# A change to a kernel

A Trainium2 kernel in Tile. Each change is traced through the code before it is run; then its result is given, and at the end why.

## The inputs

From the reference program:

~~~python
D_MODEL = 2048
BATCH = 1
SEQ = 128
DEPTH = 4
DEC_BATCH = 1
DEC_SEQ = 256
PAST_LEN = 128
GRID_W = 64
N_MIXERS = 3
HEAD_DIM = 128
EPS = 1e-6
NEG_INF = -1e30
ROPE_THETA = 10000.0
WIN_HEADS = D_MODEL // HEAD_DIM
WIN_KV_HEADS = WIN_HEADS // 4
WIN_WIDTH = WIN_HEADS * HEAD_DIM
WIN_KV_WIDTH = WIN_KV_HEADS * HEAD_DIM
WINDOW = 128
BLOCK = 128
NAT_HEADS = D_MODEL // HEAD_DIM
NAT_WIDTH = NAT_HEADS * HEAD_DIM
NAT_ROWS = 8
NAT_COLS = 16
NAT_QCOLS = 16
NAT_KCOLS = NAT_QCOLS + NAT_COLS
GMLP_WIDTH = 2 * D_MODEL
GMLP_GROUPS = 16
CHUNK = 128
kernel_name = 'hybrid_diffusion_prefix_step'
_drawn_inputs = setup_inputs
def setup_inputs(seed: int = 0) -> dict:
    key = jax.random.key(seed)
    ks = iter(jax.random.split(key, 32))
    nrm = lambda shape: jax.random.normal(next(ks), shape, jnp.float32)
    n_win, n_nat, n_gm = _n_of_kind(0), _n_of_kind(1), _n_of_kind(2)
    d = D_MODEL
    return {
        'x_prompt': nrm((BATCH, SEQ, d)),
        'x_sample': nrm((DEC_BATCH, DEC_SEQ, d)),
        'cache_win_k': nrm((DEC_BATCH, n_win, PAST_LEN, WIN_KV_HEADS, HEAD_DIM)),
        'cache_win_v': nrm((DEC_BATCH, n_win, PAST_LEN, WIN_KV_HEADS, HEAD_DIM)),
        'cache_nat_k': nrm((DEC_BATCH, n_nat, PAST_LEN, NAT_HEADS, HEAD_DIM)),
        'cache_nat_v': nrm((DEC_BATCH, n_nat, PAST_LEN, NAT_HEADS, HEAD_DIM)),
        'c': nrm((DEC_BATCH, d)),
        'c_ctx': nrm((d,)),
        'norm_g': 1.0 + 0.02 * nrm((DEPTH, d)),
        'w_ada': nrm((DEPTH, d, 3 * d)) * (0.2 * d ** -0.5),
        'b_ada': 0.02 * nrm((DEPTH, 3 * d)),
        'win_w_in': nrm((n_win, d, 2 * WIN_WIDTH + 2 * WIN_KV_WIDTH)) * d ** -0.5,
        'win_q_norm': 1.0 + 0.02 * nrm((n_win, HEAD_DIM)),
        'win_k_norm': 1.0 + 0.02 * nrm((n_win, HEAD_DIM)),
        'win_sink': nrm((n_win, WIN_HEADS)),
        'win_w_out': nrm((n_win, WIN_WIDTH, d)) * WIN_WIDTH ** -0.5,
        'nat_w_in': nrm((n_nat, d, 4 * NAT_WIDTH)) * d ** -0.5,
        'nat_q_norm': 1.0 + 0.02 * nrm((n_nat, HEAD_DIM)),
        'nat_k_norm': 1.0 + 0.02 * nrm((n_nat, HEAD_DIM)),
        'nat_rel_bias': 0.5 * nrm((n_nat, NAT_HEADS, 2 * NAT_ROWS - 1, 2 * NAT_COLS - 1)),
        'nat_w_out': nrm((n_nat, NAT_WIDTH, d)) * NAT_WIDTH ** -0.5,
        'gmlp_w_in': nrm((n_gm, d, 3 * GMLP_WIDTH)) * d ** -0.5,
        'gmlp_ln_g': 1.0 + 0.02 * nrm((n_gm, GMLP_WIDTH)),
        'gmlp_ln_b': 0.02 * nrm((n_gm, GMLP_WIDTH)),
        'gmlp_w_s': nrm((n_gm, GMLP_GROUPS, CHUNK, CHUNK)) * CHUNK ** -0.5,
        'gmlp_b_s': 1.0 + 0.02 * nrm((n_gm, GMLP_GROUPS, CHUNK)),
        'gmlp_w_out': nrm((n_gm, GMLP_WIDTH, d)) * GMLP_WIDTH ** -0.5,
    }
def setup_inputs(seed=0):
    import zlib
    import numpy as np
    out = dict(_drawn_inputs(seed))
    spreads = {}
    factors = {'cache_win_k': 8.0,
     'cache_win_v': 8.0,
     'cache_nat_k': 8.0,
     'cache_nat_v': 8.0,
     'norm_g': 2.816,
     'win_q_norm': 8.0,
     'win_k_norm': 2.699,
     'win_sink': 64.0,
     'win_w_out': 3.019,
     'nat_q_norm': 8.0,
     'nat_k_norm': 2.992,
     'nat_rel_bias': 8.0,
     'nat_w_out': 4.09,
     'gmlp_ln_g': 8.0,
     'gmlp_ln_b': 8.0,
     'gmlp_b_s': 8.0}
    for name, (base, spread) in spreads.items():
        noise = np.random.default_rng([zlib.crc32(name.encode()), seed]).standard_normal(out[name].shape)
        drawn = base * np.exp(spread * noise) if base else spread * noise
        out[name] = __import__('jax').numpy.asarray(drawn.astype(out[name].dtype))
    for name, factor in factors.items():
        out[name] = (out[name] * factor).astype(out[name].dtype)
    return out
~~~

## The kernel

This version passes the check below. Parts that the changes do not touch are left out, as marked.

~~~python
from itertools import chain
import concourse.bass as bass
import concourse.tile as tile
from concourse import mybir
from concourse.masks import make_identity
F32 = mybir.dt.float32
F32R = mybir.dt.float32r
BF16 = mybir.dt.bfloat16
AF = mybir.ActivationFunctionType
ALU = mybir.AluOpType
AX = mybir.AxisListType
P = 128
T = 384
D = 2048
EPS = 1e-6
NEG = -1e30
NR, NH, NL = 4, 3, 3
ADA_SLACK = 1.2
HEAD_GAP = (3, 4, 4, 3)
WO_AT = (5, 10)
MAIN_CP = (2, 3)
R_AT = (1, 3, 5, 6, 8, 9, 11, 12)
TAIL = 2
PE_ADA = {1: (4, 5, 6, 7), 2: (6, 7), 3: (6, 7)}
CUT = (4, 7, 10)
RD, PD = 5, 2
NPAIR, NXP = 9, 4
def _bcast(ap, axis, n):
    a = [list(x) for x in ap.ap]
    a.insert(axis, [0, n])
    return bass.AP(ap.tensor, ap.offset, a)
class _Eng:
    def __init__(self, rec, name):
        self._r, self._n = rec, name
    def __getattr__(self, op):
        def f(*a, **k):
            self._r.ops.append((self._n, op, a, k))
        return f
class Rec:
    def __init__(self, nc):
        self.real, self.ops = nc, []
        for e in ("tensor", "vector", "scalar", "gpsimd", "sync"):
            setattr(self, e, _Eng(self, e))
    def emit(self):
        for e, op, a, k in self.ops:
            getattr(getattr(self.real, e), op)(*a, **k)
class Net:
    def __init__(self, tc, pool, psum, dram, a):
        self.tc, self.nc, self.a = tc, Rec(tc.nc), a
        self.pe_t = self.dve_t = self.act_t = self.slot_t = 0.0
        self.lr = {}
        def t(name, cols, dt=F32):
            return pool.tile([P, cols], dt, name=name, tag=name)
        self.pool, self.seq = pool, 0
        self.hH, self.hL = t("hH", 16 * T, F32R), t("hL", 16 * T, F32R)
        self.pm, self.px = list(range(NPAIR)), []
        self.xt = [None] * NXP
        self.raw = [t(f"raw{i}", 1024) for i in range(NR)]
        self.H = [t(f"H{i}", 1024, F32R) for i in range(NH)]
        self.L = [t(f"L{i}", 1024, F32R) for i in range(NL)]
        self.araw = [None, None]
        self.cbc = t("cbc", 2048)
        self.qT = t("qT", 2 * T, F32R)
        self.aux = t("aux", 1536)
        self.junk = t("junk", 1024, BF16)
        self.ident = t("ident", P)
        self.identR = t("identR", P, F32R)
        self.ones = t("ones", P)
        self.mask = t("mask", 256, F32R)
        self.sel = t("sel", 4)
        self.spad = t("spad", 64)
        self.sT = t("sT", 32)
        self.normg = t("normg", 64)
        self.bada = t("bada", 192)
        self.sink = t("sink", 32)
        self.gk, self.gq = t("gk", P), t("gq", P)
        self.ada = [t(f"ada{i}", 96) for i in range(2)]
        self.accA = t("accA", 32)
        self.Av = [t(f"Av{i}", 32) for i in range(2)]
        self.st = [t(f"st{i}", 12) for i in range(6)]
        self.st_i = 0
        self.sm = [t(f"sm{i}", 24) for i in range(2)]
        self.cqs = [t(f"cq{i}", 12) for i in range(4)]
        self.c12 = t("c12", 12)
        self.bn = t("bn", 3 * 8 * 6)
        self.mv = t("mv", 6)
        self.bk = [psum.tile([P, 512], F32, name=f"bk{i}", tag=f"bk{i}") for i in range(8)]
        self.srow = dram.tile([2, D], F32, name="srow", tag="srow")
        self.xs = dram.tile([P, 16 * T], F32, name="xs", tag="xs")
        self.misc = []
        self.headq, self.heads, self.head_gap = [], [], 99
        self.heads_done = 0
        self.convq, self.conv_limit, self.conv_done, self.burst = [], 0, 0, 1
        self.ada_half, self.ada_wait, self.ada_hold = -1, 0, False
        self.units, self.uw, self.ua, self.ur, self.nd, self.pos = [], 0, 0, 0, 0, 0
        self.r_done = self.r_bank = None
    @staticmethod
    def _n(ap):
        n = 1
        for s in ap.shape[1:]:
            n *= s
        return n
    def dma(self, out, in_):
        self.nc.sync.dma_start(out, in_)
    def _v(self, cost):
        self.dve_t = max(self.dve_t, self.slot_t) + cost
    def mm(self, out, lhsT, rhs, start, stop, **kw):
        self.pe_t += max(self._n(rhs) * (4 if rhs.dtype == F32 else 1), 128) / 2400 + 0.003
        self.nc.tensor.matmul(out, lhsT, rhs, start=start, stop=stop, **kw)
    def mm3(self, out, aH, aL, bH, bL, start, stop):
        self.mm(out, aH, bH, start, False)
        self.mm(out, aH, bL, False, False)
        self.mm(out, aL, bH, False, stop)
    def trR(self, out, in_):
        self.pe_t += 0.057
        self.nc.tensor.transpose(out.bitcast(F32R), in_, self.identR)
    def vtt(self, out, in0, in1, op):
        self._v(self._n(out) / 960 + 0.07)
        self.nc.vector.tensor_tensor(out=out, in0=in0, in1=in1, op=op)
    def vts(self, out, in0, s1, s2, op0, op1=None):
        self._v(self._n(out) / 1920 + 0.13)
        if op1 is None:
            self.nc.vector.tensor_scalar(out=out, in0=in0, scalar1=s1, scalar2=None, op0=op0)
        else:
            self.nc.vector.tensor_scalar(out=out, in0=in0, scalar1=s1, scalar2=s2, op0=op0, op1=op1)
    def vstt(self, out, in0, s, in1, op0, op1):
        self._v(self._n(out) / 960 + 0.13)
        self.nc.vector.scalar_tensor_tensor(out=out, in0=in0, scalar=s, in1=in1, op0=op0, op1=op1)
    def vttr(self, out, in0, in1, op0, op1, scalar, acc):
        self._v(self._n(out) / 960 + 0.13)
        self.nc.vector.tensor_tensor_reduce(out=out, in0=in0, in1=in1, op0=op0, op1=op1, scale=1.0,
                                            scalar=scalar, accum_out=acc)
    def vcopy(self, out, in_):
        self._v(self._n(out) / 960 + 0.07)
        self.nc.vector.tensor_copy(out, in_)
    def vmax(self, out, in_):
        self._v(self._n(in_) / 960 + 0.07)
        self.nc.vector.tensor_reduce(out=out, in_=in_, op=ALU.max, axis=AX.X)
    def act(self, out, in_, f=AF.Copy, **kw):
        self.act_t = max(self.act_t, self.slot_t) + self._n(in_) / 1190 + (0.25 if kw else 0.1)
        self.nc.scalar.activation(out, in_, f, **kw)
    def ev(self, out, in_):
        if self.act_t <= self.dve_t:
            self.act(out, in_)
        else:
            self.vcopy(out, in_)
    def split(self, h, l, src):
        self.act(h, src)
        self.vtt(l, src, h.bitcast(F32), ALU.subtract)
    def pow(self, out, in_):
        n = self._n(out)
        self.nc.gpsimd.tensor_tensor(out=out, in0=in_, in1=self.c12[:, :n], op=ALU.pow)
    def new(self, tag, cols, dt=F32):
        self.seq += 1
        return self.pool.tile([P, cols], dt, name=f"{tag}_{self.seq}", tag=tag)
    def palloc(self, pref="m", dt=F32):
        for p in ((self.px, self.pm) if pref == "x" else (self.pm, self.px)):
            if p:
                i = p.pop(0)
                return i, self.new(f"pair{i}", 1536, dt)
        raise RuntimeError("no pair free")
    def prel(self, pr):
        i = pr[0]
        (self.pm if i < NPAIR else self.px).append(i)
    def scratch(self):
        a, b, c, d = (self.new(n, 896) for n in ("Pt", "PH", "PTH", "PLT"))
        self.S, self.rbc = d[:, :T], d[:, T:2 * T]
        self.sqs, self.diag = (b[:, :T], c[:, 512:896]), b[:, T:2 * T]
        self.htmp = [a[:, :T], a[:, T:2 * T], b[:, :T]]
        self.arow = c[:, :256]
    def xc(self, b):
        return self.xt[b // 4][:, b % 4 * T:(b % 4 + 1) * T]
    def stat(self):
        self.st_i = (self.st_i + 1) % len(self.st)
        return self.st[self.st_i]
    def gbank(self):
        self.g_i = (self.g_i + 1) % len(self.gl)
        if self.gl[self.g_i] == self.r_bank:
            self.g_i = (self.g_i + 1) % len(self.gl)
        return self.bk[self.gl[self.g_i]]
    def abank(self):
        self.a_i = (self.a_i + 1) % len(self.al)
        return self.bk[self.al[self.a_i]]
    def banks(self, g, a):
        self.gl, self.al, self.g_i, self.a_i = g, a, -1, -1
    def start_stream(self, units):
        self.units = units
        self.idx, cnt = [], {"w": 0, "a": 0}
        for k, _ in units:
            k = "a" if k == "a" else "w"
            self.idx.append(cnt[k])
            cnt[k] += 1
        self.at = {q: [i for i, (k, _) in enumerate(units) if k == q] for q in "war"}
        self.freed, self.a_used = [False] * cnt["w"], 0
        self.at_a, self.a_last = {}, {}
        self.prepped = 0
    def a_place(self, n):
        if n < 64:
            n = n % 12
            return (f"pair{n}", 1536) if n < 8 else (("araw0", "araw1", "ck", "cv")[n - 8], 1024)
        n %= 11
        return (f"pair{n}", 1536) if n < 9 else (("ck", "cv")[n - 9], 1024)
    def slot(self, i):
        return self.at_a[i][:, :1024] if self.units[i][0] == "a" else self.raw[self.idx[i] % NR]
    def dma_upto(self, n):
        while self.nd <= n and self.nd < len(self.units):
            k, m = self.units[self.nd][0], self.idx[self.nd]
            if k != "a" and m >= NR and not self.freed[m - NR]:
                break
            if k == "a":
                tag, cols = self.a_place(m)
                if self.a_last.get(tag, -1) >= self.a_used:
                    break
                self.a_last[tag] = m
                self.at_a[self.nd] = self.new(tag, cols)
            self.dma(self.slot(self.nd), self.units[self.nd][1])
            self.nd += 1
    def prep(self, upto):
        while self.prepped <= upto and self.prepped < len(self.at["w"]):
            j = self.at["w"][self.prepped]
            if self.nd <= j:
                self.dma_upto(j)
            if self.nd <= j:
                return
            w = self.prepped
            self.split(self.H[w % NH], self.L[w % NL], self.slot(j))
            self.lr[w] = self.dve_t
            self.freed[self.idx[j]] = True
            self.prepped += 1
    def ahead(self, w):
        ws = self.at["w"]
        self.dma_upto(ws[min(w + RD, len(ws) - 1)])
    def take(self, pd=PD):
        w = self.uw
        self.uw += 1
        self.pos = self.at["w"][w] + 1
        self.slot_t = self.pe_t
        self.ahead(w)
        self.prep(w + pd)
        assert self.prepped > w
        self.ahead(w)
        self.pe_t = max(self.pe_t, self.lr[w])
        return self.H[w % NH], self.L[w % NL]
    def take_raw(self, k):
        n = self.ua if k == "a" else self.ur
        i = self.at[k][n]
        self.ahead(self.prepped - 1)
        self.dma_upto(i)
        assert self.nd > i
        if k == "a":
            self.ua += 1
        else:
            self.ur += 1
        return i, self.slot(i)
    def raw_done(self, i):
        if self.units[i][0] == "a":
            self.a_used += 1
        else:
            self.freed[self.idx[i]] = True
    def bg(self):
        self.step_r()
        self.step_heads()
        if max(self.dve_t, self.act_t) < self.pe_t + 2:
            self.step_misc()
        self.step_conv()
        self.step_ada()
    def step_misc(self):
        for g in list(self.misc):
            try:
                next(g)
            except StopIteration:
                self.misc.remove(g)
    def spawn(self, g):
        try:
            next(g)
        except StopIteration:
            return
        self.misc.append(g)
    def step_heads(self):
        self.head_gap += 1
        for g in list(self.heads):
            try:
                next(g)
            except StopIteration:
                self.heads.remove(g)
                self.heads_done += 1
        if self.headq and self.head_gap >= HEAD_GAP[self.ada_layer] and self.headq[0][0]():
            g = self.headq.pop(0)[1]()
            next(g)
            self.heads.append(g)
            self.head_gap = 0
    def step_conv(self, burst=0):
        n, burst = 0, burst or self.burst
        while self.convq and n < burst and self.conv_done < self.conv_limit:
            ready, src = self.convq[0]
            if not ready():
                return
            self.convq.pop(0)
            c = self.conv_done % 16
            self.split(self.hH[:, c * T:(c + 1) * T], self.hL[:, c * T:(c + 1) * T], src())
            self.conv_done += 1
            n += 1
    def force(self, what, cond):
        n = 0
        while not cond():
            n += 1
            assert n < 400, what
            self.step_heads()
            self.step_misc()
            if what == "conv":
                self.step_conv(8)
    @staticmethod
    def dve_chunks(l):
        return 16 - 2 * len(PE_ADA[l]) - (2 * len(MAIN_CP) if l == 1 else 0)
    def ada_plan(self):
        self.aseq = []
        segs = [(0, 2)] + [(l, p) for l in (1, 2, 3) for p in range(3)]
        for s, (l, p) in enumerate(segs):
            if p == 2:
                nbs = [32 + c for c in range(16)]
            else:
                nbs = [part * 16 + c for c in range(8 * p, 8 * p + 8) for part in range(2) if c < self.dve_chunks(l)]
            for n, half in enumerate((0, 1) if s % 2 == 0 else (1, 0)):
                self.aseq += [(l, p, nb, i, half, n) for i, nb in enumerate(nbs)]
        self.ada_at = self.ada_dma = 0
    def ada_fetch(self):
        while self.ada_dma < min(self.ada_at + 2, len(self.aseq)):
            l, _, nb, _, half, _ = self.aseq[self.ada_dma]
            self.araw[self.ada_dma % 2] = self.new(f"araw{self.ada_dma % 2}", 1024)
            self.dma(self.araw[self.ada_dma % 2], self.a["w_adaT"][l, nb, half])
            self.ada_dma += 1
    def ada_one(self):
        l, p, nb, i, half, second = self.aseq[self.ada_at]
        if half != self.ada_half:
            self.ada_half = half
            for cond in range(2):
                self.dma(self.cbc[:, cond * 1024:(cond + 1) * 1024],
                         self.srow[cond:cond + 1, half * 1024:(half + 1) * 1024].to_broadcast([P, 1024]))
            self.ada_wait = 1
            return
        r = self.araw[self.ada_at % 2]
        for cond in range(2):
# ... lines 343 to 345 left out
            else:
                init, out = self.bada[:, l * 48 + nb:l * 48 + nb + 1], acc
            self.vttr(self.junk, r, self.cbc[:, cond * 1024:(cond + 1) * 1024], ALU.mult, ALU.add, init, out)
        self.ada_at += 1
    def step_ada(self):
        if self.ada_at >= len(self.aseq) or self.ada_hold:
            return
        self.ada_fetch()
        if self.ada_wait > 0:
            self.ada_wait -= 1
            return
        l, p = self.aseq[self.ada_at][:2]
        if l > self.ada_layer + 1 or (self.ada_layer == 0 and (l, p) == (1, 2)):
            return
        if self.dve_t + 2.4 <= self.pe_t + ADA_SLACK:
            self.ada_one()
    def ada_need(self, l, p):
        while self.ada_at < len(self.aseq) and self.aseq[self.ada_at][:2] <= (l, p):
            self.ada_fetch()
            self.ada_one()
    def mod(self, l, p, cond, c):
        col = cond * 48 + p * 16 + c
        return self.ada[l % 2][:, col:col + 1]
    def make_A(self, l, c0=0, n=16):
        ada = self.ada[l % 2].rearrange("p (c m) -> p c m", c=2)
        av = self.Av[l % 2].rearrange("p (c m) -> p c m", c=2)
        g = _bcast(self.normg[:, l * 16 + c0:l * 16 + c0 + n], 1, 2)
        self.vstt(av[:, :, c0:c0 + n], ada[:, :, 16 + c0:16 + c0 + n], 1.0, g, ALU.add, ALU.mult)
    def setup(self):
        nc, a = self.nc, self.a
        self.scratch()
        craw, th = self.arow[:, :32], self.arow[:, 32:64]
        self.dma(craw, a["cT"])
        for i in range(NXP):
            self.xt[i] = self.new(f"pair{NPAIR + i}", 1536)
            self.dma(self.xt[i], a["xT"][:, i * 1536:(i + 1) * 1536])
        self.dma_upto(10)
        nc.scalar.dma_start(self.sel, a["sel"])
        self.act(th, craw, AF.Tanh, scale=0.5)
        make_identity(nc.real, self.ident)
        nc.vector.memset(self.ones, 1.0)
        nc.vector.memset(self.c12, -0.5)
        self.vstt(th, th, 1.0, craw, ALU.add, ALU.mult)
        self.vts(self.sT, th, 0.5, None, ALU.mult)
        self.pad_s()
        nc.scalar.dma_start(self.normg, a["normg"])
        nc.scalar.dma_start(self.bada, a["bada"])
    def pad_s(self):
        self.nc.vector.memset(self.spad, 0.0)
        self.vcopy(self.spad.rearrange("p (k m) -> p k m", m=32)[:, :, 0:2],
                   self.sT[:, :4].rearrange("p (k m) -> p k m", m=2))
    def setup2(self, step):
        crow, rtmp = self.cbc, self.aux
        if step == 0:
            self.dma(crow[0:2, :], self.a["crow"])
            self.dma(self.sink, bass.AP(self.a["sink"].tensor, 0, [[0, P], [1, 32]]))
            self.act(self.identR, self.ident)
        elif step < 3:
            r = crow[0:2, (step - 1) * 1024:step * 1024]
            self.act(rtmp[0:2, :1024], r, AF.Tanh, scale=0.5)
            self.vstt(rtmp[0:2, :1024], rtmp[0:2, :1024], 1.0, r, ALU.add, ALU.mult)
            self.vts(r, rtmp[0:2, :1024], 0.5, None, ALU.mult)
        elif step == 3:
            self.dma(self.srow, crow[0:2, :])
    def ssq(self, b, last):
        if b == 0:
            self.act(self.S, self.xc(b), AF.Square)
        else:
            self.sq = self.sqs[b % 2]
            self.act(self.sq, self.xc(b), AF.Square)
            if not last:
                self.vtt(self.S, self.S, self.sq, ALU.add)
    def rstd1(self, bank):
        st, st2 = self.stat(), self.stat()
        for n, src in enumerate((self.S, self.sq)):
            for t in range(3):
                self.mm(bank[:, t:t + 1], src[:, t * P:(t + 1) * P], self.ones[:, 0:1], n + t == 0, n + t == 3,
                        skip_group_check=True)
        self.vts(st[:, :3], bank[:, :3], 1.0 / D, EPS, ALU.mult, ALU.add)
        self.pow(st2[:, :3], st[:, :3])
        self.rst = st2
    def rstd2(self, bank):
        for t in range(3):
            d = self.diag[:, t * P:(t + 1) * P]
            self.vts(d, self.ident, self.rst[:, t:t + 1], None, ALU.mult)
            self.mm(bank[:, t * P:(t + 1) * P], self.ones, d, t == 0, t == 2, skip_group_check=True)
        self.act(self.rbc, bank[:, :T])
        self.rbank = bank
    def h_step(self, l, c, p):
        if c is not None:
            tmp = self.htmp[c % 3]
            self.vtt(tmp, self.xc(c), self.rbc if c > 1 else self.rbank[:, :T], ALU.mult)
            av = self.Av[l % 2]
            parts = [(lo, hi, av[:, k * 16 + c:k * 16 + c + 1], self.mod(l, 0, k, c)) for k, lo, hi in ((0, 0, P), (1, P, T))]
            if c % 2 == 0:
                for lo, hi, s, b in parts:
                    self.vts(tmp[:, lo:hi], tmp[:, lo:hi], s, b, ALU.mult, ALU.add)
        if p is not None:
            h = self.hH[:, p * T:(p + 1) * T]
            self.act(h, self.htmp[p % 3])
        if c is not None and c % 2:
            for lo, hi, s, b in parts:
                self.act(tmp[:, lo:hi], tmp[:, lo:hi], AF.Identity, scale=s, bias=b)
        if p is not None:
            self.vtt(self.hL[:, p * T:(p + 1) * T], self.htmp[p % 3], h.bitcast(F32), ALU.subtract)
    def h_ahead(self, l, load=None):
        self.ada_hold = True
        def step(c):
            if c == 8 and self.dve_chunks(l) > 8:
                self.ada_need(l, 1)
                self.make_A(l, 8, self.dve_chunks(l) - 8)
            if c <= 16:
                self.h_step(l, c if c < 16 else None, c - 1 if c else None)
        for c in range(3):
            step(c)
        def pre(j):
            if j in (1, 3):
                self.outs(j // 2)
            if j == 3 and load:
                load()
            step(2 * j + 3)
            step(2 * j + 4)
            if j == 6:
                self.ada_hold = False
            if j == 7:
                self.px = list(range(NPAIR, NPAIR + NXP))
        return pre
    def a_unit(self, bank, H, L, c0, start, stop):
        for j in range(8):
            c = c0 + j
            hh, hl = self.hH[:, c * T:(c + 1) * T], self.hL[:, c * T:(c + 1) * T]
            w = slice(j * P, (j + 1) * P)
            self.mm(bank[:, :T], H[:, w], hh, start and j == 0, False)
            self.mm(bank[:, :T], H[:, w], hl, False, False)
            self.mm(bank[:, :T], L[:, w], hh, False, stop and j == 7)
    def b_unit(self, bk3, H, L, k):
        for j in range(2):
            c = 2 * k + j
            w = slice(j * 512, (j + 1) * 512)
            for t in range(3):
                o = c * T + t * P
                self.mm3(bk3[t], self.hH[:, o:o + P], self.hL[:, o:o + P], H[:, w], L[:, w], c == 0, c == 15)
    def a_blocks(self, n, last=False):
        banks = [self.gbank() for _ in range(n)]
        for p in range(2):
            for i in range(n):
                H, L = self.take()
                self.a_unit(banks[i], H, L, p * 8, p == 0, p == 1)
                if p == 0:
                    if last and i == n - 1:
                        self.conv_limit, self.burst = 8, 4
                    self.bg()
                else:
                    yield banks[i]
    def b_block(self, pre=None):
        bk3 = [self.gbank() for _ in range(3)]
        for k in range(8):
            H, L = self.take()
            if pre:
                pre(k)
            self.b_unit(bk3, H, L, k)
            if k < 7:
                self.bg()
        return bk3
    def x_load(self, l, b):
        i = NPAIR + b // 4
        if b % 4 == 0:
            self.force("xpair", lambda: i in self.px)
            self.px.remove(i)
            self.xt[b // 4] = self.new(f"pair{i}", 1536)
        src = self.a["xT"] if l == 0 else self.xs
        self.dma(self.xc(b), src[:, b * T:(b + 1) * T])
    def w_out(self, l, parts, pairs):
        last = l == 3
        lag = []
        def store(b):
            self.dma((self.a["y"] if last else self.xs)[:, b * T:(b + 1) * T], self.xc(b))
        def flush():
            for b in lag:
                if b < 15 or last:
                    store(b)
                if not last:
                    self.ssq(b, b == 15)
            lag.clear()
        banks = self.bk[4:6]
        def units(n0, n1):
            for n in range(n0, n1):
                c, u = divmod(n, 8)
                self.pe_ada_unit(banks[c], u, *self.take_raw("a"))
                if n == 7:
                    self.act(self.arow, banks[0][:, :256])
        for b in range(3):
            self.x_load(l, b)
        for p in range(parts):
            self.force("conv", lambda: self.conv_done >= 8 * p + 8)
            self.burst = 1
            if p == parts - 1:
                for i in pairs:
                    self.prel(i)
                assert len(self.pm) == NPAIR, self.pm
                self.scratch()
            for b in range(16):
                H, L = self.take()
                if p == 0 and b < 13:
                    self.x_load(l, b + 3)
                flush()
                bank = self.gbank()
                self.a_unit(bank, H, L, (p % 2) * 8, True, True)
                for cond, lo, hi in ((0, 0, P), (1, P, T)):
                    xs = self.xc(b)[:, lo:hi]
                    self.vstt(xs, bank[:, lo:hi], self.mod(l, 2, cond, b), xs, ALU.mult, ALU.add)
                if p == parts - 1:
                    lag.append(b)
                if p == parts - 1 and b >= 12:
                    self.ada_hold = True
                if b < 15 or p < parts - 1:
                    self.bg()
                if p == parts - 1 and not last:
                    if b == 14:
                        units(0, CUT[0])
                    for n, cp in enumerate(PE_ADA[l + 1][:-2]):
                        if b == WO_AT[n]:
                            self.pe_ada_mm(self.bk[5])
                        elif b == WO_AT[n] + 1:
                            self.pe_ada_out(l + 1, cp, self.bk[5])
            self.conv_limit = max(self.conv_limit, 8 * p + 24)
        flush()
        if not last:
# ... lines 574 to 579 left out
            def outs(c):
                self.pe_ada_out(l + 1, PE_ADA[l + 1][c - 2], banks[c])
                if c == 0:
                    self.act(self.arow, banks[1][:, :256])
            self.outs = outs
    def squares(self, pr, st, lo, hi):
        for i in range(lo, hi):
            self.act(self.junk[:, :P], pr[:, i * P:(i + 1) * P], AF.Square, accum_out=st[:, i:i + 1])
    def rope(self, X, C, S):
        ti = self.palloc("x")
        tmp = ti[1][:, :512]
        xv = X.rearrange("p (h a b f) -> p h a b f", h=4, a=2, b=2)
        tv = tmp.rearrange("p (h a b f) -> p h a b f", h=4, a=2, b=2)
        sv = S.rearrange("p (a b f) -> p a b f", a=2, b=2)
        for b in range(2):
            self.vtt(tv[:, :, :, b, :], xv[:, :, :, 1 - b, :], _bcast(sv[:, :, b, :], 1, 4), ALU.mult)
        x3 = X.rearrange("p (h d) -> p h d", h=4)
        self.vtt(x3, x3, _bcast(C, 1, 4), ALU.mult)
        self.vtt(X, X, tmp, ALU.add)
        self.prel(ti)
    def evac3(self, bk3, pr):
        for t in range(3):
            self.act(pr[:, t * 512:(t + 1) * 512], bk3[t])
    def k_gen(self, kind, li, grp, pi):
# ... lines 604 to 613 left out
        for t in range(3):
# ... lines 615 to 618 left out
            else:
                X = pr[:, t * 512:(t + 1) * 512]
# ... lines 621 to 631 left out
        hi, lo = self.palloc("x", F32R), self.palloc("x", F32R)
# ... lines 633 to 667 left out
        lo, hi, ri = self.palloc("m", F32R), self.palloc("m", F32R), self.palloc("x")
# ... lines 669 to 673 left out
        def gen():
            self.split(H[:, :512], L[:, :512], raw)
            grp["v"] = (hi, lo)
            yield
            dst = self.a["new_nat_v"] if kind == "nat" else self.a["new_win_v"][li]
            n = grp["n"] * 512 if kind == "nat" else 0
            self.dma(dst[:, n:n + 512], raw)
            self.prel(ri)
# ... lines 682 to 702 left out
        hi, lo = self.palloc("x", F32R), self.palloc("x" if grp["n"] < 3 else "m", F32R)
# ... lines 704 to 760 left out
        for t, lo, hi, src in seg:
# ... lines 762 to 774 left out
        for t, lo, hi, _ in seg:
# ... lines 776 to 792 left out
        bank = self.abank()
# ... lines 794 to 807 left out
    def bias_load(self, h):
        rb = self.a["relb"]
        bt = self.aux[:, (h % 2) * 768:(h % 2) * 768 + 768].rearrange("p (t k) -> p t k", t=2)
        for t in range(2):
            for r in range(2):
                rq = 2 * t + r
                self.dma(bt[64 * r:64 * r + 64, t, :256], rb[h, :, (7 - rq) * 64:(11 - rq) * 64])
    def z_blocks(self, h, n=1, last=False):
        for bank in self.a_blocks(n, last):
            if h % 4 == 0:
                self.zp.append(self.palloc())
            z = self.zz(h)
            self.act(z, bank[:, :T], AF.Tanh, scale=0.5)
            self.vstt(z, z, 1.0, bank[:, :T], ALU.add, ALU.mult)
            h += 1
            self.zdone = h
            self.bg()
    def zz(self, h):
        return self.zp[h // 4][1][:, (h % 4) * T:(h % 4 + 1) * T]
# ... lines 827 to 862 left out
    def tables(self, kind):
        t = self.tb[1]
        self.act(self.mask, t[:, 512:768])
        if kind == "win":
            for i in range(4):
                v = self.aux[:, i * 256:(i + 1) * 256].rearrange("p (t d) -> p t d", t=2)
                self.vtt(v, v, _bcast(t[:, i * P:(i + 1) * P], 1, 2), ALU.mult)
        self.prel(self.tb)
    def attn_layer(self, l, kind, li):
# ... lines 872 to 874 left out
        def kb(bk3, grp):
            pi = self.palloc("x")
            self.evac3(bk3, pi[1])
            self.spawn(self.k_gen(kind, li, grp, pi))
        def qb(bk3, grp):
            self.px.sort()
            pi = self.palloc("x")
            self.evac3(bk3, pi[1])
            self.spawn(self.q_gen(kind, li, grp, pi))
        def queue(grp, kvg):
            for i in range(4):
                h = grp["n"] * 4 + i
                def ready(h=h):
                    ok = "q" in grp and "k" in kvg and "v" in kvg and self.zdone >= h + (l == 3)
                    if ok and "cache" not in kvg:
                        if "asked" not in kvg and self.heads_done == h:
                            kvg["asked"] = True
                            self.spawn(self.cache_gen(kind, li if kind == "win" else h // 4, kvg))
                        return False
                    return ok
                self.headq.append((ready, lambda h=h: self.head(kind, li, h, grp, kvg, self.zz)))
        def load():
            self.tables_load(kind, li)
        grps = [{"n": g, "cq": self.cqs[g]} for g in range(4)]
# ... lines 899 to 955 left out
        def loads(nb):
            self.dma(lng, bass.AP(a["lng"].tensor, nb * 512, [[0, P], [1, 512]]))
            self.dma(lnb, bass.AP(a["lnb"].tensor, nb * 512, [[0, P], [1, 512]]))
        def loads2(nb):
            self.dma(wsb, a["wsT"][:, nb * 256:(nb + 1) * 256])
            self.dma(bsb, bass.AP(a["bs"].tensor, nb * 256, [[0, P], [1, 256]]))
# ... lines 962 to 978 left out
        def norm_gen(nb):
            pr = vp[nb][1]
            for t in range(3):
                v = pr[:, t * 512:(t + 1) * 512]
                self.vts(v, v, self.mv[:, 2 * t:2 * t + 1], st2[:, t:t + 1], ALU.subtract, ALU.mult)
                self.vtt(v, v, lng, ALU.mult)
                self.vtt(v, v, lnb, ALU.add)
                yield
            if nb < 7:
                loads(nb + 1)
# ... lines 989 to 1033 left out
    def pe_ada_unit(self, bank, u, i, r):
        pad = self.spad.rearrange("p (k m) -> p k m", k=2)
        for j in range(2):
            kc = 2 * u + j
            w = self.sT[:, 2 * kc:2 * kc + 2] if u else pad[:, j, :]
            for part in range(2):
                g = 2 * j + part
                self.pe_t -= 0.32
                self.mm(bank[32 * g:32 * g + (2 if u else 32), :256], w, r[:, j * 512 + part * 256:j * 512 + part * 256 + 256],
                        u == 0, u == 7, tile_position=(0, 32 * g))
        self.raw_done(i)
    def pe_ada_mm(self, bank, between=None):
        for u in range(8):
            self.pe_ada_unit(bank, u, *self.take_raw("a"))
            if between:
                between(u)
        self.act(self.arow, bank[:, :256])
    def pe_ada_out(self, l, cp, small):
        for k in range(2):
            self.mm(small[:, 256 + k * 4:260 + k * 4], self.arow[:, k * P:(k + 1) * P], self.sel, True, True)
        out = self.ada[l % 2].rearrange("p (c a k) -> p c a k", c=2, a=3)[:, :, 0:2, 2 * cp:2 * cp + 2]
        bb = self.bada[:, l * 48:l * 48 + 48].rearrange("p (a k) -> p a k", a=3)[:, 0:2, 2 * cp:2 * cp + 2]
        for cond in range(2):
            self.vtt(out[:, cond], small[:, 256:264].rearrange("p (k a c) -> p c a k", c=2, a=2)[:, cond], bb, ALU.add)
        self.make_A(l, 2 * cp, 2)
# ... lines 1059 to 1077 left out
    def startup(self):
        kb, vb, sb = self.bk[0:3], self.bk[3:6], self.bk[6:8]
# ... lines 1080 to 1083 left out
        def groups(cp):
            for bk3 in (kb, vb):
                H, L = self.take(0)
                for j in range(2):
                    c = 2 * cp + j
                    w = slice(j * 512, (j + 1) * 512)
                    for t in range(3):
                        o = c * T + t * P
                        self.mm3(bk3[t], self.hH[:, o:o + P], self.hL[:, o:o + P], H[:, w], L[:, w], c == 0, c == 15)
                        yield
        def gate(cp, banks):
            H, L = self.take(0)
# ... lines 1096 to 1108 left out
        def steps(it, n=16):
            for _ in range(n):
                next(it, None)
# ... lines 1112 to 1157 left out
    def gate_gen(self):
        for h in range(4):
            z, pi = self.zz(h), self.palloc("x")
            th = pi[1][:, :T]
            self.act(th, z, AF.Tanh, scale=0.5)
            self.vstt(z, th, 1.0, z, ALU.add, ALU.mult)
            self.prel(pi)
            self.zdone = h + 1
            yield
    def plan(self):
        a, u = self.a, []
        self.r_cps, late, ends = list(MAIN_CP), [], []
# ... lines 1170 to 1185 left out
        for l in range(4):
            if l in (0, 3):
                li = l // 3
                B = lambda nb: [a["win_B"][li, nb, k] for k in range(8)]
# ... lines 1190 to 1211 left out
            elif l == 1:
                B = lambda nb: [a["nat_B"][nb, k] for k in range(8)]
# ... lines 1214 to 1226 left out
        for end, t in reversed(list(zip(ends, late))):
# ... lines 1228 to 1245 left out
def _tileA(w):
    k, n = w.shape
    return w.reshape(k // 1024, 8, P, n // P, P).transpose(0, 3, 2, 1, 4).reshape(k // 1024, n // P, P, 1024)
def _tileB(w):
    k, n = w.shape
    return w.reshape(k // 256, 2, P, n // 512, 512).transpose(3, 0, 2, 1, 4).reshape(n // 512, k // 256, P, 1024)
def _arrays(inp):
# ... lines 1253 to 1284 left out
    C = np.stack([cos, cos], axis=2).reshape(2, P, P)
    S = np.stack([-sin, sin], axis=2).reshape(2, P, P)
# ... lines 1287 to 1317 left out
_OUTS = {"y": (P, 16 * T), "new_win_k": (2, P, 512), "new_win_v": (2, P, 512),
         "new_nat_k": (P, 2048), "new_nat_v": (P, 2048)}
def build(shapes):
    import concourse.bacc as bacc
    nc = bacc.Bacc("TRN2", target_bir_lowering=False, num_devices=1, dynamic_dma_scratch_size=1024)
    a = {}
    for n, s in shapes.items():
        a[n] = nc.dram_tensor("i_" + n, s, F32, kind="ExternalInput").ap()
    for n, s in _OUTS.items():
        a[n] = nc.dram_tensor("o_" + n, s, F32, kind="ExternalOutput").ap()
    with tile.TileContext(nc) as tc:
        with tc.tile_pool(name="sb", bufs=1) as pool, \
                tc.tile_pool(name="ps", bufs=1, space=bass.MemoryType.PSUM) as psum, \
                tc.tile_pool(name="dr", bufs=1, space=bass.MemoryType.DRAM) as dram, \
                tc.manual_schedule():
            net = Net(tc, pool, psum, dram, a)
            net.run()
            net.nc.emit()
    return nc, net
def kernel(**inputs):
    from concourse.bass_utils import run_bass_kernel_spmd
    arrays = _arrays(inputs)
    nc, _ = build({n: v.shape for n, v in arrays.items()})
    r = run_bass_kernel_spmd(nc, [{"i_" + n: v for n, v in arrays.items()}], core_ids=[0]).results[0]
    y = r["o_y"].reshape(P, 16, T).transpose(1, 0, 2).reshape(D, T).T
    return (y[None, :P].copy(), y[None, P:].copy(),
            r["o_new_win_k"].transpose(0, 1, 2).reshape(1, 2, P, 4, P),
            r["o_new_win_v"].reshape(1, 2, P, 4, P),
            r["o_new_nat_k"].reshape(1, 1, P, 16, P),
            r["o_new_nat_v"].reshape(1, 1, P, 16, P))
~~~

## The check

Each version is built for the chip and then run in the instruction-level simulator with its race detector on. The run must end, and the outputs must be finite and agree with the reference within bounds. A version can fail by a data race, a semaphore race, a deadlock, NaN or inf, wrong values, a read of memory that it has not written, or a refusal by the build. The simulator fills memory that was never written with NaN and refuses most reads of bytes that still belong to an earlier tile. Tile gives a tile its slot at its first write; tiles of one tag take their slots in the order in which the code first writes them, while other ready work may be reordered; a deadlock over slots is found when the kernel is built.

## Change 1, to the kernel above

~~~diff
--- before.py
+++ after.py
@@ -1,3 +1,5 @@
+import heapq
+import re
 from itertools import chain
 import concourse.bass as bass
 import concourse.tile as tile
@@ -33,16 +35,221 @@
     def __init__(self, rec, name):
         self._r, self._n = rec, name
     def __getattr__(self, op):
-        def f(*a, **k):
-            self._r.ops.append((self._n, op, a, k))
-        return f
+        return lambda *a, **k: self._r.add(self._n, op, a, k)
 class Rec:
+    GRAIN = 8
+    OUTS = ("out", "accum_out")
     def __init__(self, nc):
-        self.real, self.ops = nc, []
+        self.real, self.ops, self.bytes = nc, [], {}
         for e in ("tensor", "vector", "scalar", "gpsimd", "sync"):
             setattr(self, e, _Eng(self, e))
+        self.wr, self.rd, self.bank, self.main = {}, {}, {}, None
+    @staticmethod
+    def span(ap):
+        if not hasattr(ap, "tensor"):
+            ap = ap[:, :]
+        name = re.match(r"[A-Za-z]+\d*", ap.tensor.name).group()
+        p = [[int(v) for v in x] for x in ap.ap]
+        if name in ("i", "o"):
+            return None
+        if name in ("xs", "srow"):
+            return name, 0, 8
+        lo = int(ap.offset) % max(p[0][0], 1)
+        hi = lo + sum(s * (n - 1) for s, n in p[1:] if s > 0) + 1
+        return name, lo, hi
+    @staticmethod
+    def cols(ap):
+        n = 1
+        for s in ap.shape[1:]:
+            n *= s
+        return n
+    def cost(self, e, op, a, k):
+        n = self.cols(a[0] if a else k["out"])
+        if e == "tensor":
+            if op == "transpose":
+                d = 84 if a[0].dtype == F32R else 109
+            elif "tile_position" in k:
+                d = 128
+            elif a[2].dtype == F32R:
+                d = max((n + 32) / 2.4, 112)
+            else:
+                d = max(4 * (n + 16) / 2.4, 224)
+            return d, d + 190
+        if e == "vector":
+            if op == "tensor_tensor_reduce":
+                return n / 0.96 + 250, n / 0.96 + 330
+            if op in ("tensor_tensor", "tensor_copy", "bn_stats", "tensor_reduce"):
+                m = self.cols(k.get("in_", a[1] if len(a) > 1 else None)) if op == "tensor_reduce" else 512 if op == "bn_stats" else n
+                d = m / 0.96 + 72
+            elif op == "scalar_tensor_tensor":
+                d = n / 0.96 + (129 if hasattr(k["scalar"], "ap") else 70)
+            elif op == "tensor_scalar":
+                d = n / 1.92 + 190
+            else:
+                d = n / 0.96 + 90
+            return d, d + 90
+        if e == "scalar":
+            if op == "dma_start":
+                return 400, 2600
+            d = n / 1.2 + 97 + (75 if hasattr(k.get("scale"), "ap") or hasattr(k.get("bias"), "ap") else 0)
+            d += 95 if "accum_out" in k else 0
+            return d, d + 115
+        if e == "gpsimd":
+            return 650 + 140 * n, 750 + 140 * n
+        return 330, 2100
+    def dma_bytes(self, a):
+        n = 1
+        for s in a[0].shape:
+            n *= s
+        return n * 4
+    def add(self, e, op, a, k):
+        i = len(self.ops)
+        w = [k[x] for x in self.OUTS if x in k] + ([a[0]] if a else [])
+        r = [v for x, v in k.items() if x not in self.OUTS] + list(a[1:])
+        w = [self.span(x) for x in w]
+        r = [self.span(x) for x in r if hasattr(x, "ap") or hasattr(x, "tensor")]
+        data, order = set(), set()
+        G = self.GRAIN
+        for s in r:
+            if s:
+                for g in range(s[1] // G, (s[2] - 1) // G + 1):
+                    x = self.wr.get((s[0], g))
+                    if x is not None:
+                        data.add(x)
+        for s in w:
+            if s:
+                for g in range(s[1] // G, (s[2] - 1) // G + 1):
+                    x = self.wr.get((s[0], g))
+                    if x is not None:
+                        (order if self.ops[x][0] == e == "tensor" else data).add(x)
+                    for x in self.rd.get((s[0], g), ()):
+                        (order if self.ops[x][0] == e else data).add(x)
+                if s[0][:2] == "bk" and e == "tensor":
+                    x = self.bank.get(s[0])
+                    if x is not None:
+                        order.add(x)
+                    self.bank[s[0]] = i
+        if e == "tensor" and any(s and s[0] in ("hH", "hL") for s in r):
+            if self.main is not None:
+                order.add(self.main)
+            self.main = i
+        self.ops.append((e, op, a, k))
+        for s in r:
+            if s:
+                for g in range(s[1] // G, (s[2] - 1) // G + 1):
+                    self.rd.setdefault((s[0], g), []).append(i)
+        for s in w:
+            if s:
+                for g in range(s[1] // G, (s[2] - 1) // G + 1):
+                    self.wr[s[0], g] = i
+                    self.rd[s[0], g] = []
+        if not hasattr(self, "dep"):
+            self.dep, self.dur, self.lat, self.eng, self.load = [], [], [], [], []
+        order -= data
+        self.dep.append([(x, True) for x in data] + [(x, False) for x in order])
+        d, l = self.cost(e, op, a, k)
+        self.dur.append(d)
+        self.lat.append(l)
+        self.eng.append("tensor vector scalar gpsimd sync".split().index(e))
+        self.load.append(self.dma_bytes(a) / 395.0 if op == "dma_start" else 0)
+    SEM = 45
+    def ready_at(self, i, start, done, margin=0):
+        t, e = 0.0, self.eng[i]
+        for x, data in self.dep[i]:
+            v = start[x] + 1
+            if data:
+                v = done[x] + (35 if self.eng[x] == e else self.SEM if e else self.SEM + margin)
+            if v > t:
+                t = v
+        return t
+    def in_order(self):
+        n = len(self.ops)
+        free, dma = [0.0] * 5, 0.0
+        start, done = [0.0] * n, [0.0] * n
+        for i in range(n):
+            e = self.eng[i]
+            t = max(free[e], self.ready_at(i, start, done))
+            start[i] = t
+            free[e] = t + self.dur[i]
+            if self.load[i]:
+                dma = max(dma, t + 700) + self.load[i]
+                done[i] = max(dma + 1300, t + self.lat[i])
+            else:
+                done[i] = t + self.lat[i]
+        return start, done
+    def due(self, start):
+        n = len(self.ops)
+        late = [1e12] * n
+        for i in range(n - 1, -1, -1):
+            if self.eng[i] == 0:
+                late[i] = start[i]
+            for x, data in self.dep[i]:
+                v = late[i] - (self.lat[x] + self.load[x] + self.SEM if data else 0)
+                if v < late[x]:
+                    late[x] = v
+        return late
+    MARGIN = 250
+    def schedule(self, late):
+        n = len(self.ops)
+        succ, left = [[] for _ in range(n)], [0] * n
+        for i in range(n):
+            left[i] = len(self.dep[i])
+            for x, _ in self.dep[i]:
+                succ[x].append(i)
+        start, done = [0.0] * n, [0.0] * n
+        free, dma = [0.0] * 5, 0.0
+        wait, ready = [[] for _ in range(5)], [[] for _ in range(5)]
+        key = [float(i) if self.eng[i] == 0 else late[i] for i in range(n)]
+        for i in range(n):
+            if not left[i]:
+                heapq.heappush(wait[self.eng[i]], (0.0, i))
+        count = 0
+        while count < n:
+            best, be = None, None
+            for e in range(5):
+                if ready[e]:
+                    t = free[e]
+                elif wait[e]:
+                    t = max(free[e], wait[e][0][0])
+                else:
+                    continue
+                if best is None or t < best:
+                    best, be = t, e
+            e, t = be, best
+            while wait[e] and wait[e][0][0] <= t:
+                i = heapq.heappop(wait[e])[1]
+                heapq.heappush(ready[e], (key[i], i))
+            i = ready[e][0][1]
+            if e in (1, 2) and wait[e]:
+                end, hold = t + self.dur[i], None
+                for est, j in wait[e]:
+                    if est < end and late[j] < end and late[j] < late[i] and (hold is None or est < hold):
+                        hold = est
+                if hold is not None:
+                    free[e] = hold
+                    continue
+            heapq.heappop(ready[e])
+            start[i] = t
+            free[e] = t + self.dur[i]
+            if self.load[i]:
+                dma = max(dma, t + 700) + self.load[i]
+                done[i] = max(dma + 1300, t + self.lat[i])
+            else:
+                done[i] = t + self.lat[i]
+            count += 1
+            for s in succ[i]:
+                left[s] -= 1
+                if not left[s]:
+                    heapq.heappush(wait[self.eng[s]], (self.ready_at(s, start, done, self.MARGIN), s))
+        return start, done
+    def order(self, passes=3):
+        start, done = self.in_order()
+        for _ in range(passes):
+            start, done = self.schedule(self.due(start))
+        return sorted(range(len(self.ops)), key=lambda i: (start[i], i))
     def emit(self):
-        for e, op, a, k in self.ops:
+        for i in self.order():
+            e, op, a, k = self.ops[i]
             getattr(getattr(self.real, e), op)(*a, **k)
 class Net:
     def __init__(self, tc, pool, psum, dram, a):
~~~

### Trace

1. The diff, hunk by hunk.
 - Imports: `heapq` and `re` are added.
 - `_Eng`: each recorded call goes to `Rec.add` instead of a plain append.
 - `Rec.span`/`cols`/`cost`/`dma_bytes`: a name and a column range for each operand, and a modelled time for each operation.
 - `Rec.add`: builds RAW, WAW and WAR edges in grains of 8 columns, plus a chain per PSUM bank and a chain over matmuls that read `hH`/`hL`.
 - `ready_at`, `in_order`, `due`, `schedule`, `order`: a greedy list scheduler over five engines.
 - `emit`: issues in the new order instead of recording order.
 No shape, tag, bank or byte count changes. Every tagged tile is touched, because the order of emission changes.

2. Operand parsing. Positional calls write `a[0]`: `matmul(out, lhsT, rhs, ...)`, `activation(out, in_, f, **kw)`, `tensor_copy(out, in_)`, `dma_start(out, in_)`, `memset(self.ones, 1.0)`. Keyword calls write `out` and `accum_out`. Scalars held in tiles (`scalar1`, `scale`, `bias`, `scalar`) pass through `k.items()` into the reads. Are any reads lost? A whole tile passed as a read, such as `self.identR`, counts only if it has `ap` or `tensor`; the printed lines do not show the tile class. `span` covers an object without `tensor` by slicing it. This stays a small open risk.

3. Names. `re.match(r"[A-Za-z]+\d*", ...)` turns `pair9_57` into `pair9`, `araw0_12` into `araw0`, `PH_4` into `PH`, `c12` into `c12`. `i_xT` becomes `i` and `o_y` becomes `o`, both skipped. Inputs are only read, and the printed output stores go to disjoint parts of the outputs. `xs` and `srow` become one range 0..8, which is conservative. Successive tiles of one tag therefore share one key, so byte hazards are seen across tiles. F32 and F32R are both 4 bytes, so mixed pair tiles have comparable columns.

4. Offsets. `lo = int(ap.offset) % max(p[0][0], 1)` removes the partition part. `hi` sums positive steps; a broadcast step of 0 adds nothing. For `xc(3)`, a `[P, 384]` slice of a 1536-column tile, lo = 1152 and hi = 1536. Grains are 144 to 191. Correct.

5. PSUM. For `bk*` every tensor write is chained by `self.bank`, so a start matmul cannot move past another group's matmul in that bank. The Trainium skill's PSUM page says that `first_mm` clears bits over the bank and the written quadrants; the chain keeps those clears in recorded order. Reads by ScalarE or VectorE depend on the last write of each grain, and a later write depends on those reads. Accumulation order is kept.

6. `make_identity(nc.real, self.ident)` bypasses the recorder and is emitted while recording, before everything else. Its readers come later in every order. It closes.

7. Termination of `schedule`. Edges point only to earlier indices, so the graph has no cycle. The `hold` branch sets `free[e] = hold` with hold above t: all entries with est <= t were popped into `ready`. It advances. All n operations are emitted, and sorting by (start, index) keeps dependent operations in order, since an order edge adds 1 to the start and a data edge more.

8. Byte hazards are thus preserved. Is tile lifetime preserved too? The pool has `bufs=1`, and `new` creates a fresh tile for a tag. Its slot is given at its first write and can be had only once the old tile's accesses are finished. In recording order, all uses of the old tile come before the new tile's first write. `add` has no edge for this: apart from the chains per PSUM bank and over `hH`/`hL`, an edge exists only where grains overlap. When the new tile's first write covers part of the columns, accesses of the old tile to other columns get no edge to it.

9. First place: `x_load`. At b = 0, 4, 8, 12 it makes `self.new(f"pair{i}", 1536)`, then `self.dma(self.xc(b), src[...])`. For b = 0 the write is `pair9` columns 0..384. In layer 0 the source is `xT`, skipped by `span`, so the only edges are WAR or WAW on grains 0 to 47 of `pair9`. In recording order `force("xpair", ...)` has waited until the previous holder was released. That holder may come from `palloc("x", ...)` for hi and lo parts; rope and gate temporaries use the same pool. Readers of its columns 384..1535 give no edge to this DMA. The head lines are left out, so which head reads which columns is not claimed.

10. Second place: z and the streamed ada weights. `zz(h)` is columns (h % 4)*384 onward in a pair. Head 14 is 768..1152 and head 15 is 1152..1536. In the attention layers, z pairs return to the pool with `for i in pairs: self.prel(i)` at the last part. The stream then does `self.at_a[self.nd] = self.new(tag, cols)` with `(f"pair{n}", 1536)` and `slot` returns `[:, :1024]`. The DMA writes columns 0..1023, grains 0 to 127. Head 15's z uses grains 144 to 191, so none of its accesses gives an edge. Layer 1's ada set has 4 column pairs times 8 units = 32 units, and `n %= 11` walks `pair0` to `pair8`, so every m pair is visited.

11. Does the scheduler actually move such a DMA? On sync there is no hold: that branch is for `e in (1, 2)`. An operation enters `ready` once its edges are met and issues at `free[4]`, costing 330 ns of queue time. The byte load delays `done`, not the issue. `late` orders only operations that are ready together. Heads start at least `HEAD_GAP` calls apart, so there is likely a gap of several weight units between the last touch of columns below 1024 and the last touch of column 1152 up. The DMA into the pair can fall in that gap. Nothing in `due` stops it: late times set priority, not an earliest time.

12. Could another edge close this? The raw weight loads are held by WAR on all 1024 columns of `raw{i}`, but they are different operations; sync operations are not chained in recorded order. The `self.main` chain covers tensor reads of `hH`/`hL` only. `freed` and `a_used` acted while recording and leave no edge. So nothing closes it.

13. Consequence. The list holds a first write of new `pairN` before remaining accesses of old `pairN`. With one slot, the new tile needs the old one's release, which depends on all its accessors, among them instructions placed later. The sync queue stops at that DMA; behind it stand weight loads for main matmuls which PE has before the head work that would finish the old tile. The wait closes into a cycle. Under a fixed manual schedule, the slot simply cannot be given at that point. Both are slot deadlocks found at build.

14. Whole-tile rewrites do not show this: `araw0` is 1024 columns written by one DMA, so every old reader has an edge. The scratch tiles `PLT`, written first in 0..384, have the same weakness as step 9, with more distance in time.

15. Weighing. Byte dependencies, PSUM groups and scheduler termination hold. The missing edge between tile generations of one tag is met first, with prefetch DMAs to partial columns of `pair*` as its main carriers. It would show before any value is computed. The forecast is a slot deadlock at build.

Verdict before the run: it deadlocks (chance of passing: 24 in 100).

### Result

The version deadlocked.

~~~text
DeadlockException: Deadlock detected!
Tile pair11_79_205 (needed by I-2072, InstActivation from kernel.py::253) is waiting for a slot of tag 'pair11' of pool 'sb' (bufs=1); all of that tag's slots are held by pair11_99_225.
If the tiles on a line above must be live at the same time, raise bufs= for their tag or give some of them another tag.
  line 1547, in kernel: nc, _ = build({n: v.shape for n, v in arrays.items()})
  line 1535, in build: with tile.TileContext(nc) as tc:
~~~

## Trying a fix

Step 8 found it: activation I-2072 still needs `pair11_79_205`, but `pair11_99_225` already holds the only slot. A repair must order whole generations of a tag. Separately, `add` filters reads by `ap` or `tensor`; whole tiles may fail that test, so `shape` is tested.

~~~diff
--- before.py
+++ after.py
@@ -45,17 +45,19 @@
             setattr(self, e, _Eng(self, e))
         self.wr, self.rd, self.bank, self.main = {}, {}, {}, None
+        self.gens = {}
     @staticmethod
     def span(ap):
         if not hasattr(ap, "tensor"):
             ap = ap[:, :]
-        name = re.match(r"[A-Za-z]+\d*", ap.tensor.name).group()
+        m = re.match(r"([A-Za-z]+\d*)(_\d+)?", ap.tensor.name)
+        name = m.group(1)
         p = [[int(v) for v in x] for x in ap.ap]
         if name in ("i", "o"):
             return None
         if name in ("xs", "srow"):
-            return name, 0, 8
+            return name, 0, 8, m.group()
         lo = int(ap.offset) % max(p[0][0], 1)
         hi = lo + sum(s * (n - 1) for s, n in p[1:] if s > 0) + 1
-        return name, lo, hi
+        return name, lo, hi, m.group()
     @staticmethod
     def cols(ap):
@@ -108,5 +110,5 @@
         r = [v for x, v in k.items() if x not in self.OUTS] + list(a[1:])
         w = [self.span(x) for x in w]
-        r = [self.span(x) for x in r if hasattr(x, "ap") or hasattr(x, "tensor")]
+        r = [self.span(x) for x in r if hasattr(x, "shape")]
         data, order = set(), set()
         G = self.GRAIN
@@ -146,4 +148,15 @@
         if not hasattr(self, "dep"):
             self.dep, self.dur, self.lat, self.eng, self.load = [], [], [], [], []
+        for s in r + w:
+            if s:
+                old = self.gens.get(s[0])
+                if old is None or old[0] != s[3]:
+                    for x in (old[1] if old else ()):
+                        if x != i:
+                            (order if self.ops[x][0] == e else data).add(x)
+                    self.gens[s[0]] = (s[3], [i])
+                elif old[1][-1] != i:
+                    order.add(old[1][0])
+                    old[1].append(i)
         order -= data
         self.dep.append([(x, True) for x in data] + [(x, False) for x in order])
~~~

The first recorded access of each generation follows every access of the previous one, and the generation's other accesses follow that first one. So no later tile can take a slot early, whatever columns it touches. All edges point backwards, so scheduling still ends. The extra edges number about one per access and keep tile space unchanged. Risks are tensor names that do not identify a generation, and a race or hazard in the new order that the deadlock hid. Chance of passing: 66 in 100.

The patched version passed the check.

The run confirms the repair as a whole in the simulator (it was not run on a chip). It cures the fault: the scheduler still reorders, but gives up moves across tiles of one tag that a single slot cannot allow. Tiles never renewed also get an edge to their first access, which this fault did not need. The `shape` hunk was not tested alone and is not proven. The forecast's "about one per access" undercounts: an access can bring two edges, one to its tile's first access and one from the next tile's first.

## Why change 1 failed

The deciding rule is stated with the check: a tile gets its slot at its first write, and tiles of one tag are first written in the order in which the code writes them. With `bufs=1`, every access of one tile must finish before the next tile's first write can run (step 8), whatever columns the two touch. Before the change, `emit` followed recording order, which kept that sequence.

On a chip. The build stops while the instructions are being ordered, so no program exists and nothing reaches a chip.

The trace in hindsight. The forecast was right, and step 8 decided it: `add` has no edge for tile lifetime.

Step 13 is false for this run in direction: "the new tile needs the old one's release". The newer tile already holds the slot, and the older one waits. Since a slot is given at the first write, the older tile had not been written at all, so not only its "remaining accesses" had been left behind. The same step's "The sync queue stops at that DMA" is not what the message reports either: the instruction in need is an activation.

Step 10 discusses `pair0` to `pair8`, which are not the reported tag. It rests on the left-out `plan`, and step 11's timing gap was a guess that no run tested. Step 9 named the right family of pairs, though a DMA as the culprit remains unshown.

The second carrier, partial DMAs into the m pairs, gets the same tile edges in the patched version. The result does not settle step 2's doubt about whole-tile reads, because the patched version changed that filter together with the tile edges.

To carry over. When a change reorders recorded instructions over single-slot tags, check that the dependency graph orders whole tiles of a tag, not only overlapping columns, so that each tile's first write and all its later accesses come before the next tile's first write.
